# Attention stage: query and key transposes and their PSUM evacuations issued one tile ahead of the score matmuls

A Trainium2 kernel in raw Bass, reviewed for correctness before it was run.

## The reference

~~~python
import math
import jax
import jax.numpy as jnp
from jax import lax
import numpy as np
D_MODEL = 1024
BATCH = 1
SEQ = 2048
DEPTH = 1
ATTN_HEADS = 8
HEAD_DIM = 64
D_ATTN = ATTN_HEADS * HEAD_DIM
RNN_BLOCKS = 8
D_RNN = 512
RNN_BLOCK_W = D_RNN // RNN_BLOCKS
D_MIX = D_ATTN + D_RNN
D_IN = 3 * D_ATTN + 2 * D_RNN
DILATED_BRANCHES = ((128, 1), (512, 4), (2048, 16))
Q_BLOCK = 128
REL_BUCKETS = 32
REL_MAX_DIST = 2048
CONV_WIDTH = 4
RG_C = 8.0
N_GROUPS = 4
EXPERTS_PER_GROUP = 8
N_EXPERTS = N_GROUPS * EXPERTS_PER_GROUP
TOP_K = 2
D_EXPERT = 512
MOE_BLOCK = 128
EPS = 1e-6
NEG_INF = -1e30
kernel_name = 'hymba_dilated_rglru_hmoe'
def rms_norm(x, gain):
    xf = x.astype(jnp.float32)
    y = xf * lax.rsqrt(jnp.mean(xf * xf, axis=-1, keepdims=True) + EPS)
    return (y * gain.astype(jnp.float32)).astype(x.dtype)
def t5_bucket(dist):
    exact = REL_BUCKETS // 2
    d = jnp.maximum(dist, 1).astype(jnp.float32)
    log_b = exact + (jnp.log(d / exact) / math.log(REL_MAX_DIST / exact) * (REL_BUCKETS - exact)).astype(jnp.int32)
    return jnp.where(dist < exact, dist, jnp.minimum(log_b, REL_BUCKETS - 1))
def dilated_branch(q, k, v, rel_table, window, dil):
    b, s, h, e = q.shape
    span = dil * Q_BLOCK
    s_pad = -(-s // span) * span
    n_blk = s_pad // span
    sub_len = s_pad // dil
    pad = ((0, 0), (0, s_pad - s), (0, 0), (0, 0))
    qb = jnp.pad(q, pad).reshape(b, n_blk, Q_BLOCK, dil, h, e)
    def key_windows(t):
        t = jnp.pad(t, pad).reshape(b, sub_len, dil, h, e)
        t = jnp.pad(t, ((0, 0), (Q_BLOCK, 0), (0, 0), (0, 0), (0, 0)))
        t = t.reshape(b, n_blk + 1, Q_BLOCK, dil, h, e)
        return jnp.concatenate([t[:, :-1], t[:, 1:]], axis=2)
    kw = key_windows(k)
    vw = key_windows(v)
    j_idx = jnp.arange(2 * Q_BLOCK)
    steps = jnp.arange(Q_BLOCK)[:, None] + Q_BLOCK - j_idx[None, :]
    band = (steps >= 0) & (steps <= window // dil)
    first = (jnp.arange(n_blk)[:, None, None] == 0) & (j_idx[None, None, :] < Q_BLOCK)
    valid = band[None] & ~first
    bias = rel_table[t5_bucket(jnp.maximum(steps, 0) * dil)]
    bias = jnp.transpose(bias, (2, 0, 1)).astype(jnp.float32)
    logits = jnp.einsum('bnirhe,bnjrhe->bnrhij', qb, kw).astype(jnp.float32) + bias
    logits = jnp.where(valid[None, :, None, None], logits, NEG_INF)
    m = jnp.max(logits, axis=-1, keepdims=True)
    p = jnp.exp(logits - m)
    denom = jnp.sum(p, axis=-1, keepdims=True)
    o = jnp.einsum('bnrhij,bnjrhe->bnirhe', (p / denom).astype(v.dtype), vw)
    lse = (m + jnp.log(denom))[..., 0]
    o = o.reshape(b, s_pad, h, e)[:, :s]
    lse = jnp.transpose(lse, (0, 1, 4, 2, 3)).reshape(b, s_pad, h)[:, :s]
    return o, lse
def dilated_attention(q, k, v, rel_table):
    outs = []
    lses = []
    for window, dil in DILATED_BRANCHES:
        o, lse = dilated_branch(q, k, v, rel_table, window, dil)
        outs.append(o)
        lses.append(lse)
    w = jax.nn.softmax(jnp.stack(lses, axis=-1), axis=-1)
    o = sum(outs[i].astype(jnp.float32) * w[..., i, None] for i in range(len(outs)))
    return o.astype(q.dtype)
def lru_combine(left, right):
    a_l, b_l = left
    a_r, b_r = right
    return a_l * a_r, a_r * b_l + b_r
def rglru_branch(xr, gr, conv_w, conv_b, w_a, b_a, w_x, b_x, lam):
    b, s, c = xr.shape
    u = lax.conv_general_dilated(xr, conv_w[:, None, :], window_strides=(1,),
                                 padding=((CONV_WIDTH - 1, 0),),
                                 dimension_numbers=('NWC', 'WIO', 'NWC'),
                                 feature_group_count=c) + conv_b
    ub = u.reshape(b, s, RNN_BLOCKS, RNN_BLOCK_W)
    r = jax.nn.sigmoid(jnp.einsum('bsgi,gij->bsgj', ub, w_a) + b_a).reshape(b, s, c)
    i = jax.nn.sigmoid(jnp.einsum('bsgi,gij->bsgj', ub, w_x) + b_x).reshape(b, s, c)
    log_a = -RG_C * r.astype(jnp.float32) * jax.nn.softplus(-lam.astype(jnp.float32))
    a = jnp.exp(log_a)
    drive = jnp.sqrt(-jnp.expm1(2.0 * log_a)) * (i * u).astype(jnp.float32)
    _, hseq = lax.associative_scan(lru_combine, (a, drive), axis=1)
    return hseq.astype(xr.dtype) * jax.nn.gelu(gr)
def expert_mlp(xb, wg, wu, wd):
    return (jax.nn.silu(xb @ wg) * (xb @ wu)) @ wd
def hier_moe(h, wr_g, br_g, wr_e, br_e, w_gate, w_up, w_down):
    b, s, d = h.shape
    m = b * s
    hf = h.reshape(m, d)
    g_logits = (hf @ wr_g + br_g).astype(jnp.float32)
    _, g_sel = lax.top_k(g_logits, 1)
    g_w = jnp.take_along_axis(jax.nn.softmax(g_logits, axis=-1), g_sel, axis=-1)
    e_logits = (hf @ wr_e + br_e).astype(jnp.float32).reshape(m, N_GROUPS, EXPERTS_PER_GROUP)
    e_logits = jnp.take_along_axis(e_logits, g_sel[:, :, None], axis=1)[:, 0]
    e_top, e_idx = lax.top_k(e_logits, TOP_K)
    gate = (g_w * jax.nn.softmax(e_top, axis=-1)).reshape(-1)
    expert = (g_sel * EXPERTS_PER_GROUP + e_idx).reshape(-1)
    token = jnp.repeat(jnp.arange(m), TOP_K)
    n_assign = m * TOP_K
    order = jnp.argsort(expert)
    e_sorted = expert[order]
    tok_sorted = token[order]
    counts = jnp.zeros((N_EXPERTS,), jnp.int32).at[expert].add(1)
    padded = (counts + MOE_BLOCK - 1) // MOE_BLOCK * MOE_BLOCK
    starts = jnp.cumsum(counts) - counts
    p_ends = jnp.cumsum(padded)
    p_starts = p_ends - padded
    dest = p_starts[e_sorted] + jnp.arange(n_assign) - starts[e_sorted]
    n_rows = n_assign + N_EXPERTS * MOE_BLOCK
    n_blocks = n_rows // MOE_BLOCK
    rows = jnp.zeros((n_rows, d), h.dtype).at[dest].set(hf[tok_sorted])
    block_expert = jnp.minimum(
        jnp.searchsorted(p_ends, jnp.arange(n_blocks) * MOE_BLOCK, side='right'), N_EXPERTS - 1)
    def run_block(args):
        xb, e = args
        return expert_mlp(xb, w_gate[e], w_up[e], w_down[e])
    out_rows = lax.map(run_block, (rows.reshape(n_blocks, MOE_BLOCK, d), block_expert)).reshape(n_rows, d)
    contrib = (out_rows[dest].astype(jnp.float32) * gate[order][:, None]).astype(h.dtype)
    return jnp.zeros((m, d), h.dtype).at[tok_sorted].add(contrib).reshape(b, s, d)
def setup_inputs(seed: int = 0) -> dict:
    key = jax.random.key(seed)
    ks = jax.random.split(key, 24)
    f32 = jnp.float32
    def nrm(k, shape, scale):
        return jax.random.normal(k, shape, f32) * scale
    def gain(k, shape):
        return 1.0 + 0.01 * jax.random.normal(k, shape, f32)
    a0 = jax.random.uniform(ks[12], (DEPTH, D_RNN), f32, minval=0.9, maxval=0.999)
    return {
        'x': nrm(ks[0], (BATCH, SEQ, D_MODEL), 1.0),
        'rel_bias_table': nrm(ks[1], (REL_BUCKETS, ATTN_HEADS), 0.2),
        'norm_mix': gain(ks[2], (DEPTH, D_MODEL)),
        'w_in': nrm(ks[3], (DEPTH, D_MODEL, D_IN), D_MODEL ** -0.5),
        'q_norm': gain(ks[4], (DEPTH, HEAD_DIM)),
        'k_norm': gain(ks[5], (DEPTH, HEAD_DIM)),
        'conv_w': nrm(ks[6], (DEPTH, CONV_WIDTH, D_RNN), CONV_WIDTH ** -0.5),
        'conv_b': nrm(ks[7], (DEPTH, D_RNN), 0.01),
        'rg_w_a': nrm(ks[8], (DEPTH, RNN_BLOCKS, RNN_BLOCK_W, RNN_BLOCK_W), RNN_BLOCK_W ** -0.5),
        'rg_b_a': nrm(ks[9], (DEPTH, RNN_BLOCKS, RNN_BLOCK_W), 0.01),
        'rg_w_x': nrm(ks[10], (DEPTH, RNN_BLOCKS, RNN_BLOCK_W, RNN_BLOCK_W), RNN_BLOCK_W ** -0.5),
        'rg_b_x': nrm(ks[11], (DEPTH, RNN_BLOCKS, RNN_BLOCK_W), 0.01),
        'rg_lambda': jnp.log(a0) - jnp.log1p(-a0),
        'norm_attn_out': gain(ks[13], (DEPTH, D_ATTN)),
        'norm_rnn_out': gain(ks[14], (DEPTH, D_RNN)),
        'w_out': nrm(ks[15], (DEPTH, D_MIX, D_MODEL), D_MIX ** -0.5),
        'norm_ffn': gain(ks[16], (DEPTH, D_MODEL)),
        'router_group_w': nrm(ks[17], (DEPTH, D_MODEL, N_GROUPS), D_MODEL ** -0.5),
        'router_group_b': nrm(ks[18], (DEPTH, N_GROUPS), 0.01),
        'router_expert_w': nrm(ks[19], (DEPTH, D_MODEL, N_EXPERTS), D_MODEL ** -0.5),
        'router_expert_b': nrm(ks[20], (DEPTH, N_EXPERTS), 0.01),
        'expert_w_gate': nrm(ks[21], (DEPTH, N_EXPERTS, D_MODEL, D_EXPERT), D_MODEL ** -0.5),
        'expert_w_up': nrm(ks[22], (DEPTH, N_EXPERTS, D_MODEL, D_EXPERT), D_MODEL ** -0.5),
        'expert_w_down': nrm(ks[23], (DEPTH, N_EXPERTS, D_EXPERT, D_MODEL), D_EXPERT ** -0.5),
    }
def reference(x, rel_bias_table, norm_mix, w_in, q_norm, k_norm, conv_w, conv_b,
              rg_w_a, rg_b_a, rg_w_x, rg_b_x, rg_lambda, norm_attn_out, norm_rnn_out,
              w_out, norm_ffn, router_group_w, router_group_b, router_expert_w,
              router_expert_b, expert_w_gate, expert_w_up, expert_w_down):
    b, s, _ = x.shape
    scale = HEAD_DIM ** -0.5
    splits = [D_ATTN, 2 * D_ATTN, 3 * D_ATTN, 3 * D_ATTN + D_RNN]
    for l in range(DEPTH):
        hn = rms_norm(x, norm_mix[l])
        z = hn @ w_in[l]
        q, k, v, xr, gr = jnp.split(z, splits, axis=-1)
        q = rms_norm(q.reshape(b, s, ATTN_HEADS, HEAD_DIM), q_norm[l]) * scale
        k = rms_norm(k.reshape(b, s, ATTN_HEADS, HEAD_DIM), k_norm[l])
        v = v.reshape(b, s, ATTN_HEADS, HEAD_DIM)
        attn = dilated_attention(q, k, v, rel_bias_table).reshape(b, s, D_ATTN)
        rnn = rglru_branch(xr, gr, conv_w[l], conv_b[l], rg_w_a[l], rg_b_a[l],
                           rg_w_x[l], rg_b_x[l], rg_lambda[l])
        mix = jnp.concatenate([rms_norm(attn, norm_attn_out[l]), rms_norm(rnn, norm_rnn_out[l])], axis=-1)
        x = x + mix @ w_out[l]
        x = x + hier_moe(rms_norm(x, norm_ffn[l]), router_group_w[l], router_group_b[l],
                         router_expert_w[l], router_expert_b[l], expert_w_gate[l],
                         expert_w_up[l], expert_w_down[l])
    return x
_drawn_inputs = setup_inputs
def setup_inputs(seed=0):
    import zlib
    import numpy as np
    out = dict(_drawn_inputs(seed))
    spreads = {}
    factors = {'norm_mix': 2.753,
     'q_norm': 4.91,
     'k_norm': 4.29,
     'rg_b_a': 8.0,
     'rg_b_x': 8.0,
     'norm_attn_out': 5.015,
     'norm_rnn_out': 4.57,
     'norm_ffn': 4.222,
     'router_group_b': 4.864,
     'router_expert_b': 5.376}
    for name, (base, spread) in spreads.items():
        noise = np.random.default_rng([zlib.crc32(name.encode()), seed]).standard_normal(out[name].shape)
        drawn = base * np.exp(spread * noise) if base else spread * noise
        out[name] = jnp.asarray(drawn.astype(out[name].dtype))
    for name, factor in factors.items():
        out[name] = (out[name] * factor).astype(out[name].dtype)
    return out
~~~

## The kernel before

This version passed the check below.

Parts that the change does not touch are left out, as marked.

~~~python
from contextlib import ExitStack
import numpy as np
import concourse.bass as bass
from concourse import mybir
F32 = mybir.dt.float32
F32R = mybir.dt.float32r
I32 = mybir.dt.int32
U32 = mybir.dt.uint32
ALU = mybir.AluOpType
ACT = mybir.ActivationFunctionType
X = mybir.AxisListType.X
P = 128
SEQ, DM = 2048, 1024
HEADS, HD = 8, 64
D_ATTN, D_RNN = 512, 512
RNN_W = 64
D_QKV = 3 * D_ATTN
D_IN = D_QKV + 2 * D_RNN
TILES = SEQ // P
KM = DM // P
BRANCHES = ((128, 1), (512, 4), (2048, 16))
QB = 128
BUCKETS, MAX_DIST = 32, 2048
CONV = 4
RG_C = 8.0
GROUPS, PER_GROUP = 4, 8
EXPERTS = GROUPS * PER_GROUP
TOP_K = 2
DE = 512
EPS = 1e-6
NEG = -1e30
BIG = 1e30
TW = 3 * QB - 1
OW = D_ATTN + 2 * HEADS
MAX_BLOCKS = SEQ * TOP_K // P + EXPERTS - 1
MIN_BLOCKS = SEQ * TOP_K // P
# ... lines 37 to 54 left out
class Scope:
# ... lines 56 to 65 left out
    def sb(self, name, shape, dt=F32):
        return self.ctx.enter_context(self.nc.sbuf_tensor(f"{self.name}_{name}", shape, dt))
    def ps(self, name, shape, dt=F32):
        return self.ctx.enter_context(self.nc.psum_tensor(f"{self.name}_{name}", shape, dt))
    def sem(self, name):
        sem = self.ctx.enter_context(self.nc.semaphore(f"{self.name}_{name}"))
        self.sems.append(sem.num)
        return sem
    def pool_sem(self, name):
        return self.nc.alloc_semaphore(f"{self.name}_{name}")
# ... lines 76 to 89 left out
def column(ap, n):
    return ap.rearrange("a (k p) -> p (a k)", p=P)
def wait(engine, sem, value):
    if not isinstance(value, int) or value > 0:
        engine.wait_ge(sem, value)
def project_and_recur(nc, x, norm_mix, w_in, conv_w, conv_b, rg_w_a, rg_b_a, rg_w_x, rg_b_x,
                      rg_lambda, qkv, rnn_t):
    CH = 512
    NCH = SEQ // CH
    TC = CH // P
    WC = 256
    NW = D_IN // WC
    NR = 2 * D_RNN // WC
    NX = D_RNN // WC
    NQK = 2 * D_ATTN // WC
    CT = D_RNN // P
    HW = WC // HD
    AHEAD = 3
    w_cols = [D_QKV + n * WC for n in range(NR)] + [n * WC for n in range(NW - NR)]
    with Scope(nc, "a") as s:
# ... lines 110 to 189 left out
        NCONV = CONV * CT
        def chunks(engine, body):
            with engine.Fori(0, NCH - 1) as c:
                body(c, False)
# ... lines 194 to 305 left out
        def _(act):
            def square(c, t):
                act.wait_ge(x_in[t], 16 * (c + 1))
                wait(act, ss_done[(t - 1) % TC], c + 1 if t else c)
                act.activation(junk[:, :], x_t[:, t, :], ACT.Square, accum_out=ss[:, t:t + 1]
                               ).then_inc(ss_done[t], 1)
            def hn_split(c, t):
                act.wait_ge(tr_done[t], c + 1)
                act.activation(hn_hi[:, :, t * P:(t + 1) * P], tr_ps[:, :, :], ACT.Copy).then_inc(hi_done, 1)
            def w_split(c, n):
                j, m = n % 2, (NW // 2) * c + n // 2
                act.wait_ge(w_loaded[j], 16 * (m + 1))
                wait(act, mm_done[j], m)
                act.activation(w_hi[:, j, :, :], w_raw[:, j, :, :], ACT.Copy).then_inc(whi_done, 1)
            for t in range(TC):
                square(0, t)
# ... lines 322 to 326 left out
            act.wait_ge(coef_step, 2)
            act.activation(sp[:, 1, :], sp[:, 0, :], ACT.Exp, scale=-1.0).then_inc(exp_lam, 1)
            act.wait_ge(wg_in, 16 * 12)
            def body(c, last):
                for n in range(NW):
# ... lines 332 to 370 left out
                    else:
                        i = n - NR
                        wait(act, z_out[i % 2], 16 * ((NW - NR) // 2 * c + i // 2))
                        act.activation(z[:, i % 2, :, :], mm_ps[:, j, :, :].rearrange("p b (t n) -> p (b t) n", n=WC),
                                       ACT.Copy).then_inc(ev_done[j], 1)
                    if not (last and n + 2 >= NW):
                        w_split(c, n + 2)
# ... lines 378 to 381 left out
        def _(dve):
# ... lines 383 to 431 left out
            def body(c, last):
                for n in range(NW):
# ... lines 434 to 473 left out
                    if 0 <= i < NQK:
# ... lines 475 to 479 left out
                        dve.tensor_tensor(zv, zv, z_rs[:, :].unsqueeze(2).to_broadcast([P, TC * HW, HD]),
                                          ALU.mult).then_inc(zn_done, 1)
                if not last:
                    hn_split(c + 1, TC - 1)
            chunks(dve, body)
        @block.tensor
        def _(pe):
# ... lines 487 to 502 left out
            def body(c, last):
                wait_lo = TC * c + TC
                pe.wait_ge(lo_done, wait_lo)
                for n in range(NW):
# ... lines 507 to 517 left out
                    for t in range(TC):
# ... lines 519 to 524 left out
                        if n == 5:
# ... lines 526 to 528 left out
                            for g in two:
                                k = 2 * t + g
                                pe.wait_ge(gsig_done[g], CT * c + k // 2)
                                pe.matmul(g_ps[:, g, :], wg[:, k // CT, k % CT, :], u[:, k % CT, :],
                                          start=True, stop=True).then_inc(gmm_done[g], 1)
                        if n == NW - 1 and not last:
                            transposes(c + 1, t)
            chunks(pe, body)
def attend(nc, rel_table, one_hot, q_norm, k_norm, qkv, toeplitz, attn_o):
    NB = len(BRANCHES)
    TT = 4
    NG = TILES // TT
    HU = HEADS // 2
    UG = 2 * TT
    TRL, PVL = 2, 3
    with Scope(nc, "b") as s:
# ... lines 545 to 551 left out
        gq = s.sb("gq", [P, 1])
        gqk = s.sb("gqk", [P, 1])
        qk_in = s.sb("qk_in", [P, TT, 2 * D_ATTN])
        v_in = s.sb("v_in", [P, TT, D_ATTN])
        q_t = s.sb("q_t", [P, 2, 4, P])
        k_t = s.sb("k_t", [P, TT, 4, P])
        sc = s.sb("sc", [P, 2, HU, 2 * QB])
        p = s.sb("p", [P, 4, HU, 2 * QB])
        pt = s.sb("pt", [P, 2, HU, 2, QB])
        ow = s.sb("ow", [P, TT, OW])
        gate = s.sb("gate", [P, 2])
        t_ps = s.ps("t_ps", [P, 4, P])
        s_ps = s.ps("s_ps", [P, 2, 2, 2, 2 * QB])
        pt_ps = s.ps("pt_ps", [P, 2, 2, 2, QB])
# ... lines 566 to 570 left out
        trow_ev = s.sem("trow_ev")
        trow_out = s.pool_sem("trow_out")
        bias_in = [s.pool_sem(f"bias_in{b}") for b in range(NB)]
        exchanged = s.sem("exchanged")
        flip_mm = s.sem("flip_mm")
        flip_ev = s.sem("flip_ev")
        gqk_done = s.sem("gqk_done")
        qk_loaded = [s.sem(f"qk_loaded{j}") for j in range(TT)]
        v_loaded = [s.sem(f"v_loaded{j}") for j in range(TT)]
        qT = s.sem("qT")
        qT_ev = s.sem("qT_ev")
        kT = s.sem("kT")
        kT_ev = s.sem("kT_ev")
        qk_done = s.sem("qk_done")
        gated = s.sem("gated")
        sc_done = s.sem("sc_done")
        p_done = s.sem("p_done")
        pt_done = [s.sem(f"pt_done{j}") for j in range(2)]
        pt_ev = [s.sem(f"pt_ev{j}") for j in range(2)]
        pv_done = s.sem("pv_done")
        o_ev = s.sem("o_ev")
        stored = [s.pool_sem(f"stored{j}") for j in range(TT)]
        block = s.block()
        def groups(engine, body):
            body(0, 0, 0, True)
            with engine.Fori(1, NG) as G:
                body(0, G, G, False)
            with engine.Fori(NG, 2 * NG) as G:
                body(1, G, G - NG, False)
            body(2, 2 * NG, 0, True)
            with engine.Fori(2 * NG + 1, 3 * NG) as G:
                body(2, G, G - 2 * NG, False)
        def halves(b, peeled, j):
            if j < 0:
                return (1,) if b == 2 and not peeled else (0, 1)
            return (1,) if b == 2 or (b == 1 and j == 0) or (b == 0 and peeled and j == 0) else (0, 1)
        def tile_rows(t, b, i, j):
            v = t.rearrange("(n q d) c -> n d q c", d=BRANCHES[b][1], q=QB)
            if b == 0:
                v = v[bass.ds(TT * i + j, 1), 0, :, :]
            elif b == 1:
                v = v[j, bass.ds(i, 1), :, :]
            else:
                v = v[0, bass.ds(TT * i + j, 1), :, :]
            return v.rearrange("a q c -> (a q) c")
        @block.sync
        def _(sync):
            sync.dma_start(rel[0:BUCKETS, :], rel_table).then_inc(setup_in, 16)
            sync.dma_start(oh[:, :], one_hot).then_inc(setup_in, 16)
            with nc.allow_non_contiguous_dma(reason="64 gains, one to a partition"):
                for h in range(2):
                    dims = slice(h * HD, (h + 1) * HD)
                    sync.dma_start(gq[dims, :], q_norm.rearrange("a d -> d a")).then_inc(setup_in, 16)
                    sync.dma_start(gk[dims, :], k_norm.rearrange("a d -> d a")).then_inc(setup_in, 16)
            def body(b, G, i, peeled):
                for j in range(TT):
                    wait(sync, kT, TT * (G - 1) + j + 1)
                    sync.dma_start(qk_in[:, j, :], tile_rows(qkv, b, i, j)[:, 0:2 * D_ATTN]
                                   ).then_inc(qk_loaded[j], 16)
                    wait(sync, pv_done, UG * (G - 1) + 2 * (j + 1) + 2)
                    sync.dma_start(v_in[:, j, :], tile_rows(qkv, b, i, j)[:, 2 * D_ATTN:]
                                   ).then_inc(v_loaded[j], 16)
            groups(sync, body)
        @block.gpsimd
        def _(pool):
            pool.memset(ident[:, :], 0.0).then_inc(ident_step, 1)
            pool.wait_ge(ident_step, 1)
            pool.affine_select(out=exchange[:, :], in_=ident[:, :], compare_op=ALU.not_equal, fill=1.0,
                               base=1 - P, pattern=[[1, P]], channel_multiplier=1).then_inc(exchanged, 1)
            pool.wait_ge(exchanged, 1)
            pool.affine_select(out=ident[:, :], in_=ident[:, :], compare_op=ALU.not_equal, fill=1.0, base=0,
                               pattern=[[-1, P]], channel_multiplier=1).then_inc(consts, 1)
            pool.wait_ge(trow_ev, NB)
            pool.dma_start(toeplitz, trow[:, :]).then_inc(trow_out, 16)
            pool.wait_ge(trow_out, 16)
            for b in range(NB):
                src = bass.AP(toeplitz.tensor, b * TW, [[1, P], [NB * TW, HEADS], [1, 2 * QB]])
                pool.dma_start(bias[:, b, :, :], src).then_inc(bias_in[b], 16)
            def body(b, G, i, peeled):
                for j in range(TT):
                    pool.wait_ge(o_ev, TT * G + j + 1)
                    pool.dma_start(tile_rows(attn_o[b * SEQ:(b + 1) * SEQ, :], b, i, j), ow[:, j, :]
                                   ).then_inc(stored[j], 16)
            groups(pool, body)
            for j in range(TT):
                pool.wait_ge(stored[j], 16 * NB * NG)
        @block.scalar
        def _(act):
            act.wait_ge(gqk_done, 1)
            def pt_copy(V, k, w):
                act.wait_ge(pt_done[0], V + 1)
                wait(act, pv_done, V - 1)
                act.activation(pt[:, k % 2, 0:2, w[0]:2, :], pt_ps[:, 0, :, w[0]:2, :], ACT.Copy
                               ).then_inc(pt_ev[0], 1)
            def body(b, G, i, peeled):
                for k in range(UG):
                    U, j, hq = UG * G + k, k // 2, k % 2
                    T = TT * G + j
                    if hq == 0:
                        act.wait_ge(qT, T + 1)
                        wait(act, qk_done, 2 * (T - 1))
                        act.activation(q_t[:, j % 2, :, :], t_ps[:, :, :], ACT.Copy, scale=gqk[:, 0:1]
                                       ).then_inc(qT_ev, 1)
                    if not (isinstance(G, int) and G == 0 and k < TRL):
                        pt_copy(U - TRL, k, halves(b, peeled, (k - TRL) // 2))
                    if hq == 0:
                        act.wait_ge(kT, T + 1)
                        act.activation(k_t[:, j, :, :], t_ps[:, :, :], ACT.Copy).then_inc(kT_ev, 1)
                    w = halves(b, peeled, j)[0] * QB
                    for x in range(HU):
                        h = HU * hq + x
                        act.wait_ge(sc_done, HU * U + x + 1)
                        if x == 0:
                            for q in range(2):
                                wait(act, pt_done[q], U - 3)
                        act.activation(p[:, k % 4, x, w:], sc[:, k % 2, x, w:], ACT.Exp, scale=-1.0,
                                       bias=ow[:, j, D_ATTN + h:D_ATTN + h + 1],
                                       accum_out=ow[:, j, D_ATTN + HEADS + h:D_ATTN + HEADS + h + 1]
                                       ).then_inc(p_done, 1)
            groups(act, body)
            for k in range(TRL):
                pt_copy(UG * 3 * NG + k - TRL, k, (1,))
        @block.vector
        def _(dve):
            dve.memset(rel[BUCKETS:BUCKETS + 1, :], NEG).then_inc(consts, 1)
            dve.wait_ge(setup_in, 16 * 6)
            dve.tensor_tensor(gqk[:, :], gq[:, :], gk[:, :], ALU.mult).then_inc(gated, 1)
            dve.wait_ge(gated, 1)
            dve.tensor_scalar(gqk[:, :], gqk[:, :], HD * HD ** -0.5, None, ALU.mult).then_inc(gqk_done, 1)
            for b in range(NB):
                dve.wait_ge(trow_mm, b + 1)
                dve.tensor_copy(trow[:, b * TW:(b + 1) * TW], s_ps[0:HEADS, 0, b % 2, :, :]
                                .rearrange("p a n -> p (a n)")[:, 0:TW]).then_inc(trow_ev, 1)
            for n in range(NB * HEADS):
                dve.wait_ge(flip_mm, n + 1)
                dve.tensor_copy(bias[:, n // HEADS, n % HEADS, :], s_ps[:, n % 2, 0, 0, :]).then_inc(flip_ev, 1)
            dve.wait_ge(flip_ev, NB * HEADS)
            def pt_copy(V, k, w):
                dve.wait_ge(pt_done[1], V + 1)
                wait(dve, pv_done, V - 1)
                dve.tensor_copy(pt[:, k % 2, 2:4, w[0]:2, :], pt_ps[:, 1, :, w[0]:2, :]).then_inc(pt_ev[1], 1)
            def o_copy(V, j):
                dve.wait_ge(pv_done, V + 1)
                dve.tensor_copy(ow[:, j % TT, 0:D_ATTN], o_ps[:, :, :].rearrange("p h d -> p (h d)")
                                ).then_inc(o_ev, 1)
            def body(b, G, i, peeled):
                for k in range(UG):
                    U, j, hq = UG * G + k, k // 2, k % 2
                    if not (isinstance(G, int) and G == 0 and k < TRL):
                        pt_copy(U - TRL, k, halves(b, peeled, (k - TRL) // 2))
                    if hq == 0 and not (isinstance(G, int) and G == 0 and k < PVL):
                        o_copy(U - PVL, (k - PVL) // 2)
                    w = halves(b, peeled, j)[0] * QB
                    for x in range(HU):
                        h, pp, o = HU * hq + x, x // 2, x % 2
                        if x == 0:
                            dve.wait_ge(qk_done, U + 1)
                            wait(dve, p_done, HU * (U - 1))
                            if hq == 0:
                                wait(dve, stored[j], 16 * G)
                            dve.wait_ge(gated, U + 1)
                            dve.tensor_copy(gate[:, 0:1], gqk[:, :]).then_inc(gated, 1)
                        dve.tensor_tensor_reduce(
                            sc[:, k % 2, x, w:], s_ps[:, k % 2, o, pp, w:], bias[:, b, h, w:], -1.0, BIG,
                            ALU.add, ALU.min, ow[:, j, D_ATTN + h:D_ATTN + h + 1]).then_inc(sc_done, 1)
            groups(dve, body)
            last = UG * 3 * NG
            pt_copy(last - 2, 0, (1,))
            o_copy(last - 3, TT - 2)
            pt_copy(last - 1, 1, (1,))
            o_copy(last - 1, TT - 1)
        @block.tensor
        def _(pe):
            pe.wait_ge(consts, 2)
            pe.wait_ge(setup_in, 16 * 6)
            for b in range(NB):
                if b == 2:
                    pe.wait_ge(trow_ev, 1)
                pe.matmul(s_ps[0:HEADS, 0, b % 2, :, :].rearrange("p a n -> p (a n)")[:, 0:TW], rel[:, :],
                          oh[:, b * TW:(b + 1) * TW], start=True, stop=True).then_inc(trow_mm, 1)
            pe.wait_ge(trow_ev, NB)
            for n in range(NB * HEADS):
                if n % HEADS == 0:
                    pe.wait_ge(bias_in[n // HEADS], 16)
                wait(pe, flip_ev, n - 1)
                pe.matmul(s_ps[:, n % 2, 0, 0, :], exchange[:, :], bias[:, n // HEADS, n % HEADS, :],
                          start=True, stop=True).then_inc(flip_mm, 1)
            pe.wait_ge(flip_ev, NB * HEADS)
            def transposes(T, j, of, c0, done):
                for k in range(4):
                    ins = pe.transpose(t_ps[:, k, :], qk_in[:, j, c0 + k * P:c0 + (k + 1) * P], ident[:, :])
                ins.then_inc(done, 1)
            def p_transposes(V, k, w):
                for pp in range(2):
                    pe.wait_ge(p_done, HU * V + 2 * pp + 2)
                    wait(pe, pt_ev[pp], V)
                    for o in range(2):
                        for n in w:
                            ins = pe.transpose(pt_ps[:, pp, o, n, :], p[:, (k - TRL) % 4, 2 * pp + o, n * QB:(n + 1) * QB],
                                               ident[:, :])
                    ins.then_inc(pt_done[pp], 1)
            def pv(V, G, k, w):
                j, hq = k // 2, k % 2
                for pp in range(2):
                    pe.wait_ge(pt_ev[pp], V + 1)
                if hq == 0:
                    pe.wait_ge(v_loaded[j], 16 * (G + 1))
                    wait(pe, o_ev, TT * G + j)
                for x in range(HU):
                    h = HU * hq + x
                    for n in w:
                        ins = pe.matmul(o_ps[:, h, :], pt[:, k % 2, x, n, :],
                                        v_in[:, (j - 1 + n) % TT, h * HD:(h + 1) * HD],
                                        start=(n == w[0]), stop=(n == 1))
                ins.then_inc(pv_done, 1)
            def body(b, G, i, peeled):
                for k in range(UG):
                    U, j, hq = UG * G + k, k // 2, k % 2
                    T, w = TT * G + j, halves(b, peeled, j)
                    start = isinstance(G, int) and G == 0
                    if hq == 0:
                        pe.wait_ge(qk_loaded[j], 16 * (G + 1))
                        wait(pe, kT_ev, T)
                        transposes(T, j, "q", 0, qT)
                    if not (start and k < TRL):
                        p_transposes(U - TRL, k, halves(b, peeled, (k - TRL) // 2))
                    if hq == 0:
                        pe.wait_ge(qT_ev, T + 1)
                        transposes(T, j, "k", D_ATTN, kT)
                    if not (start and k < PVL):
                        kk = (k - PVL) % UG
                        pv(U - PVL, G if k >= PVL else G - 1, kk, halves(b, peeled, (k - PVL) // 2))
                    if hq == 0:
                        pe.wait_ge(kT_ev, T + 1)
                    wait(pe, sc_done, HU * (U - 1))
                    for pp in range(2):
                        for n in w:
                            for o in range(2):
                                dims = slice(o * HD, (o + 1) * HD)
                                ins = pe.matmul(s_ps[:, k % 2, o, pp, n * QB:(n + 1) * QB],
                                                q_t[dims, j % 2, 2 * hq + pp, :],
                                                k_t[dims, (j - 1 + n) % TT, 2 * hq + pp, :], start=True, stop=True)
                    ins.then_inc(qk_done, 1)
            groups(pe, body)
            last = UG * 3 * NG
            p_transposes(last - 2, 0, (1,))
            pv(last - 3, 3 * NG - 1, UG - 3, (1,))
            p_transposes(last - 1, 1, (1,))
            pv(last - 2, 3 * NG - 1, UG - 2, (1,))
            pv(last - 1, 3 * NG - 1, UG - 1, (1,))
def mix(nc, x, attn_o, rnn_t, norm_attn, norm_rnn, w_out, norm_ffn, wr_g, br_g, wr_e, br_e,
                  x2_d, h_d, lg):
    NB = len(BRANCHES)
    CT = D_RNN // P
    NR = GROUPS + EXPERTS
    WS = 4
    with Scope(nc, "c") as s:
        ident = s.sb("ident", [P, P])
        ones = s.sb("ones", [P, P])
        ob = s.sb("ob", [P, 2, NB, OW])
        x_t = s.sb("x_t", [P, 2, DM])
        rt = s.sb("rt", [P, 2, CT, P])
        rsq = s.sb("rsq", [P, CT, P])
        rg = s.sb("rg", [P, CT, P])
        wb = s.sb("wb", [P, NB, D_ATTN])
        at = s.sb("at", [P, D_ATTN])
        junk = s.sb("junk", [P, DM])
        sm = s.sb("sm", [P, 4, NB, HEADS])
        sh = s.sb("sh", [P, 3, HEADS])
        st = s.sb("st", [P, 7])
        half = s.sb("half", [P, 1])
        eps_a = s.sb("eps_a", [P, 1])
        eps_x = s.sb("eps_x", [P, 1])
        ga = s.sb("ga", [P, D_ATTN])
        gf = s.sb("gf", [P, DM])
        gr = s.sb("gr", [P, CT])
# ... lines 847 to 908 left out
        def rows(ap, t):
            return ap.rearrange("(t p) c -> t p c", p=P)[bass.ds(t, 1), :, :].rearrange("a p c -> (a p) c")
        def steps(engine, step):
            for t in range(-1, 4):
                step(t, t % 2, t // 2)
            with engine.Fori(2, TILES // 2 - 1) as m:
                for j in two:
                    step(2 * m + j, j, m)
            for t in range(TILES - 2, TILES + 3):
                step(t, t % 2, t // 2)
        def has(t, d):
            return not isinstance(t, int) or 0 <= t + d < TILES
        def ahead(j, m):
            return (1, m) if j == 0 else (0, m + 1)
        def behind(j, m):
            return (1, m - 1) if j == 0 else (0, m)
        @block.sync
        def _(sync):
# ... lines 927 to 947 left out
            for k in range(KM):
                wait(sync, wo_lo, k - WS + 1)
                sync.dma_start(w_raw[:, k % WS, :], wo_v[:, k, :]).then_inc(wo_in[k % WS], 16)
                if k == 1:
                    sync.dma_start(ga[:, :], norm_attn.to_broadcast([P, D_ATTN])).then_inc(small_in, 16)
                    with nc.allow_non_contiguous_dma(reason="512 gains, by channel"):
                        sync.dma_start(gr[:, :], column(norm_rnn, CT)).then_inc(small_in, 16)
# ... lines 955 to 978 left out
        def _(pool):
            pool.memset(half[:, :], -0.5).then_inc(pool_step, 1)
            pool.memset(eps_a[:, :], D_ATTN * EPS).then_inc(pool_step, 1)
            pool.memset(eps_x[:, :], DM * EPS).then_inc(pool_step, 1)
            pool.memset(ident[:, :], 0.0).then_inc(pool_step, 1)
            pool.memset(ones[:, :], 1.0).then_inc(pool_step, 1)
            pool.wait_ge(pool_step, 5)
            pool.affine_select(out=ident[:, :], in_=ident[:, :], compare_op=ALU.not_equal, fill=1.0, base=0,
                               pattern=[[-1, P]], channel_multiplier=1).then_inc(consts, 1)
            def inverse_root(t, done, src, step, eps, out, rdone):
                pool.wait_ge(done, t + 1)
                if step is not None:
                    pool.tensor_tensor(st[:, out:out + 1], src, eps[:, :], ALU.add).then_inc(step, 1)
# ... lines 992 to 1011 left out
        def _(act):
            for k in range(KM):
                act.wait_ge(wo_in[k % WS], 16 * (k // WS + 1))
                act.activation(w_hi[:, k, :], w_raw[:, k % WS, :], ACT.Copy).then_inc(wo_hi, 1)
            def step(t, j, m):
                ja, jb = ahead(j, m)[0], behind(j, m)[0]
                if has(t, 0):
                    act.wait_ge(aT_done, t + 1)
                    wait(act, y_done[1], t - 1)
                    act.activation(a_hi[:, j, :, :], a_ps[:, :, :], ACT.Copy).then_inc(ahi_done, 1)
                if has(t, -2):
                    act.wait_ge(hT_done, t - 1)
                    wait(act, lg_mm, t - 2)
                    act.activation(ht[:, :, :], h_ps[:, :, :], ACT.Copy).then_inc(hT_ev, 1)
                if has(t, 1):
                    act.wait_ge(dm_done, t + 2)
# ... lines 1028 to 1032 left out
                if has(t, -1):
                    for n in two:
                        act.wait_ge(x2_done[n], t)
                    act.wait_ge(ssa_done, t + 2 if has(t, 1) else TILES)
                    act.activation(junk[:, :], x_t[:, jb, :], ACT.Square, accum_out=st[:, 2:3]).then_inc(ssx_done, 1)
                if has(t, 1):
                    act.wait_ge(rg_done, t + 2)
                    wait(act, y_done[1], t)
                    act.activation(r_hi[:, ja, :, :], rg[:, :, :], ACT.Copy).then_inc(rhi_done, 1)
            steps(act, step)
        @block.vector
        def _(dve):
            dve.wait_ge(small_in, 16 * 3)
            dve.tensor_scalar(ga[:, :], ga[:, :], D_ATTN ** 0.5, None, ALU.mult).then_inc(gains_done, 1)
            dve.tensor_scalar(gr[:, :], gr[:, :], D_RNN ** 0.5, None, ALU.mult).then_inc(gains_done, 1)
            dve.tensor_scalar(gf[:, :], gf[:, :], DM ** 0.5, None, ALU.mult).then_inc(gains_done, 1)
# ... lines 1049 to 1065 left out
            def merge(t, j, m):
                MS = 4
# ... lines 1068 to 1130 left out
        def _(pe):
# ... lines 1132 to 1146 left out
            def step(t, j, m):
# ... lines 1148 to 1171 left out
                if has(t, -2):
                    pe.wait_ge(hT_ev, t - 1)
                    pe.wait_ge(ssr_ev, t + 1 if has(t, 0) else TILES)
                    wait(pe, lg_ev, t - 2)
                    if isinstance(t, int) and t == 2:
# ... lines 1177 to 1182 left out
BLOCK_COLS = MAX_BLOCKS + 2
B_EXP, B_FIRST, B_NEW, B_ORD, B_COUNT = (i * BLOCK_COLS for i in range(5))
def route(nc, lg, slots_d, gates, slots, table):
    NB = BLOCK_COLS
    T, E, G, EG = TILES, EXPERTS, GROUPS, PER_GROUP
    with Scope(nc, "d") as s:
# ... lines 1189 to 1269 left out
        def _(dve):
            n = [0]
            def done():
                n[0] += 1
                return n[0]
            def op(out, a, b, alu):
                dve.tensor_tensor(out, a, b, alu).then_inc(step, 1)
                dve.wait_ge(step, done())
            def reduce(out, a, alu):
                dve.tensor_reduce(out, a, X, alu).then_inc(step, 1)
                dve.wait_ge(step, done())
            def scaled(out, a, c, b, o0, o1):
                dve.scalar_tensor_tensor(out=out, in0=a, scalar=c, in1=b, op0=o0, op1=o1).then_inc(step, 1)
                dve.wait_ge(step, done())
            def over_t(ap, m):
                return ap.unsqueeze(2).to_broadcast([P, T, m])
# ... lines 1286 to 1317 left out
            dve.reciprocal(v[:, 9, :], v[:, 8, :]).then_inc(step, 1)
            dve.wait_ge(step, done())
            dve.tensor_copy(gates[:, 0, :], v[:, 9, :]).then_inc(step, 1)
            done()
            op(gates[:, 1, :], v[:, 9, :], v[:, 7, :], ALU.mult)
            dve.wait_ge(rank_mm, 1)
            dve.memset(sums[:, 0, :], 0.0).then_inc(step, 1)
            dve.wait_ge(step, done())
            for t in range(T):
                op(sums[:, t + 1, :], sums[:, t, :], c_ps[:, t, :], ALU.add)
            op(rank[:, :, :], r_ps[:, :, :], sums[:, 0:T, :], ALU.add)
            dve.tensor_tensor_scan(start[:, 0, :], ones[:, 0:E], sums[:, T, :], 0.0, ALU.mult, ALU.add
                                   ).then_inc(step, 1)
            dve.wait_ge(step, done())
            op(start[:, 1, :], start[:, 0, :], sums[:, T, :], ALU.subtract)
            op(place[:, :, :], rank[:, :, :], over_e(start[:, 1, :], E), ALU.add)
# ... lines 1334 to 1337 left out
            dve.tensor_scalar(bv[:, 0, 0:T], iota_b[:, 0:T], float(P), None, ALU.mult).then_inc(step, 1)
            dve.wait_ge(step, done())
            op(more[:, :, :], sums[:, T, :].unsqueeze(2).to_broadcast([P, E, T]),
               bv[:, 0, 0:T].unsqueeze(1).to_broadcast([P, E, T]), ALU.is_gt)
            reduce(nb[:, :], more[:, :, :], ALU.add)
            dve.tensor_tensor_scan(pend[:, :], ones[:, 0:E], nb[:, :], 0.0, ALU.mult, ALU.add).then_inc(step, 1)
            dve.wait_ge(step, done())
            op(le[:, 0, :, :], pend[:, :].unsqueeze(1).to_broadcast([P, NB, E]),
               iota_b[:, :].unsqueeze(2).to_broadcast([P, NB, E]), ALU.is_le)
# ... lines 1347 to 1351 left out
            dve.tensor_scalar(bt[:, B_EXP:B_EXP + NB], bv[:, 1, :], float(E - 1), None, ALU.min).then_inc(step, 1)
            dve.wait_ge(step, done())
            op(bv[:, 3, :], iota_b[:, :], bv[:, 2, :], ALU.subtract)
            scaled(bv[:, 5, :], bv[:, 3, :], float(P), bv[:, 7, :], ALU.mult, ALU.add)
# ... lines 1356 to 1358 left out
            done()
            dve.wait_ge(step, done())
            scaled(bt[:, B_NEW:B_NEW + NB], bv[:, 3, :], 0.0, bv[:, 6, :], ALU.is_equal, ALU.mult)
            dve.tensor_tensor_scan(bt[:, B_ORD:B_ORD + NB], ones[:, 0:NB], bt[:, B_NEW:B_NEW + NB], -1.0,
# ... lines 1363 to 1365 left out
            done()
            dve.wait_ge(step, done())
            dve.tensor_copy(table[:, :], bt[:, :]).then_inc(step, 1)
            dve.wait_ge(step, done())
def experts(nc, table, slots_d, h_d, w_gate, w_up, w_down, y_d):
    KD = DE // P
    PC = 2
    with Scope(nc, "e") as s:
# ... lines 1374 to 1425 left out
        block = s.block()
        def read(engine, at, b, lo, hi):
            if isinstance(b, int):
                ap = table[0:1, at + b:at + b + 1]
            else:
                ap = table[0:1, bass.ds(at + b, 1)]
            return engine.value_load(ap, min_val=lo, max_val=hi)
        def begun(engine, b):
            return read(engine, B_ORD, b, 0, EXPERTS - 1) + 1
        def count(engine):
            return read(engine, B_COUNT, 0, 0, MAX_BLOCKS - MIN_BLOCKS) + MIN_BLOCKS
        def of(ap, e):
            return ap[0][bass.ds(e, 1), :, :].rearrange("a (k p) n -> (a p) k n", p=P)
        @block.sync
        def _(sync):
            def load(b, new, weights):
                e = read(sync, B_EXP, b, 0, EXPERTS - 1)
                o = begun(sync, b) if new else None
                for raw, src, loaded, split in weights:
                    if new:
                        sync.wait_ge(split, PC * (o - 1))
                    sync.dma_start(raw[:, :, :], of(src, e)).then_inc(loaded, 16)
            def load_if_new(b, weights):
                with sync.If(read(sync, B_NEW, b, 0, 1) > 0):
# ... lines 1450 to 1494 left out
        def _(act):
            def split(b, o, raw, hi, loaded, used, done):
                act.wait_ge(loaded, 16 * o)
                wait(act, used, b)
                n = raw.shape[1] // PC
                for i in range(PC):
                    act.activation(hi[:, i * n:(i + 1) * n, :], raw[:, i * n:(i + 1) * n, :], ACT.Copy
                                   ).then_inc(done, 1)
            def x_high(b):
                act.wait_ge(xT_done, b + 1)
                wait(act, u_done, b)
                act.activation(x_hi[:, :, :], x_ps[:, :, :], ACT.Copy).then_inc(xhi_done, 1)
            def silu(b):
                act.wait_ge(g_done, b + 1)
                wait(act, hm_done, b)
                act.activation(sg[:, :], g_ps[:, :], ACT.Silu).then_inc(silu_done, 1)
            def m_high(b):
                act.wait_ge(mT_done, b + 1)
                wait(act, d_done, b)
                act.activation(m_hi[:, :, :], m_ps[:, :, :], ACT.Copy).then_inc(mhi_done, 1)
            def y_half(b):
                act.wait_ge(d_done, b + 1)
                wait(act, y_out, 16 * b)
                act.activation(yo[:, 0:512], y_ps[:, 0, :], ACT.Copy).then_inc(yev_done[0], 1)
            g = (g_raw, g_hi, g_in, g_done, ghi_done)
            u = (u_raw, u_hi, u_in, u_done, uhi_done)
# ... lines 1521 to 1550 left out
        def _(dve):
            def split(b, o, raw, hi, lo, hi_done, done):
                n = raw.shape[1] // PC
                for i in range(PC):
                    dve.wait_ge(hi_done, PC * (o - 1) + i + 1)
                    c = slice(i * n, (i + 1) * n)
                    dve.tensor_tensor(lo[:, c, :], raw[:, c, :], hi[:, c, :].bitcast(F32), ALU.subtract
                                      ).then_inc(done, 1)
            def x_low(b):
                dve.wait_ge(xhi_done, b + 1)
# ... lines 1561 to 1661 left out
def combine(nc, x2_d, y_d, gates, slots, out):
    NS = 4
# ... lines 1664 to 1716 left out
def build(nc, x, rel_bias_table, norm_mix, w_in, q_norm, k_norm, conv_w, conv_b, rg_w_a, rg_b_a, rg_w_x,
          rg_b_x, rg_lambda, norm_attn_out, norm_rnn_out, w_out, norm_ffn, router_group_w, router_group_b,
          router_expert_w, router_expert_b, expert_w_gate, expert_w_up, expert_w_down, one_hot, out):
    def scratch(name, shape, dt=F32):
        return nc.dram_tensor(name, shape, dt, kind="Internal").ap()
# ... lines 1722 to 1742 left out
def kernel(x, rel_bias_table, norm_mix, w_in, q_norm, k_norm, conv_w, conv_b, rg_w_a, rg_b_a, rg_w_x,
# ... lines 1744 to 1757 left out
    ins = [nc.dram_tensor(n, a.shape, mybir.dt.from_np(a.dtype), kind="ExternalInput").ap()
           for n, a in arrays.items()]
    out = nc.dram_tensor("out", x.shape, F32, kind="ExternalOutput").ap()
# ... lines 1761 to 1765 left out
~~~

## The change

In `attend`, the tensor engine transposes each tile's queries and keys into `t_ps`, and the scalar engine copies them to `q_t` and `k_t`. Both used to happen inside the unit that needed them, so the score matmuls waited on that round trip. The change does tile 0 ahead of the loops. The first unit of each tile then prepares the next tile's queries and the second unit its keys, through a shared helper `following` that crosses group and branch boundaries. In the last branch's loop, a run-time `If` skips the preparation after the final group.

~~~diff
--- before.py
+++ after.py
@@ -603,8 +603,17 @@
         def halves(b, peeled, j):
             if j < 0:
                 return (1,) if b == 2 and not peeled else (0, 1)
             return (1,) if b == 2 or (b == 1 and j == 0) or (b == 0 and peeled and j == 0) else (0, 1)
+        def following(engine, b, G, k, prepare):
+            j = k // 2 + 1
+            if j < TT:
+                prepare(TT * G + j, j, G, k % 2)
+            elif b == NB - 1 and not isinstance(G, int):
+                with engine.If(G < NB * NG - 1):
+                    prepare(TT * (G + 1), 0, G + 1, k % 2)
+            else:
+                prepare(TT * (G + 1), 0, G + 1, k % 2)
         def tile_rows(t, b, i, j):
             v = t.rearrange("(n q d) c -> n d q c", d=BRANCHES[b][1], q=QB)
             if b == 0:
                 v = v[bass.ds(TT * i + j, 1), 0, :, :]
@@ -656,27 +665,30 @@
                 pool.wait_ge(stored[j], 16 * NB * NG)
         @block.scalar
         def _(act):
             act.wait_ge(gqk_done, 1)
+            def next_evacuation(T, j, G, hq):
+                if hq == 0:
+                    act.wait_ge(qT, T + 1)
+                    wait(act, qk_done, 2 * (T - 1))
+                    act.activation(q_t[:, j % 2, :, :], t_ps[:, :, :], ACT.Copy, scale=gqk[:, 0:1]
+                                   ).then_inc(qT_ev, 1)
+                else:
+                    act.wait_ge(kT, T + 1)
+                    act.activation(k_t[:, j, :, :], t_ps[:, :, :], ACT.Copy).then_inc(kT_ev, 1)
+            for hq in range(2):
+                next_evacuation(0, 0, 0, hq)
             def pt_copy(V, k, w):
                 act.wait_ge(pt_done[0], V + 1)
                 wait(act, pv_done, V - 1)
                 act.activation(pt[:, k % 2, 0:2, w[0]:2, :], pt_ps[:, 0, :, w[0]:2, :], ACT.Copy
                                ).then_inc(pt_ev[0], 1)
             def body(b, G, i, peeled):
                 for k in range(UG):
                     U, j, hq = UG * G + k, k // 2, k % 2
-                    T = TT * G + j
-                    if hq == 0:
-                        act.wait_ge(qT, T + 1)
-                        wait(act, qk_done, 2 * (T - 1))
-                        act.activation(q_t[:, j % 2, :, :], t_ps[:, :, :], ACT.Copy, scale=gqk[:, 0:1]
-                                       ).then_inc(qT_ev, 1)
                     if not (isinstance(G, int) and G == 0 and k < TRL):
                         pt_copy(U - TRL, k, halves(b, peeled, (k - TRL) // 2))
-                    if hq == 0:
-                        act.wait_ge(kT, T + 1)
-                        act.activation(k_t[:, j, :, :], t_ps[:, :, :], ACT.Copy).then_inc(kT_ev, 1)
+                    following(act, b, G, k, next_evacuation)
                     w = halves(b, peeled, j)[0] * QB
                     for x in range(HU):
                         h = HU * hq + x
                         act.wait_ge(sc_done, HU * U + x + 1)
@@ -755,12 +767,20 @@
                 wait(pe, flip_ev, n - 1)
                 pe.matmul(s_ps[:, n % 2, 0, 0, :], exchange[:, :], bias[:, n // HEADS, n % HEADS, :],
                           start=True, stop=True).then_inc(flip_mm, 1)
             pe.wait_ge(flip_ev, NB * HEADS)
-            def transposes(T, j, of, c0, done):
+            def next_transposes(T, j, G, hq):
+                c0, done = (0, qT) if hq == 0 else (D_ATTN, kT)
+                if hq == 0:
+                    pe.wait_ge(qk_loaded[j], 16 * (G + 1))
+                    wait(pe, kT_ev, T)
+                else:
+                    pe.wait_ge(qT_ev, T + 1)
                 for k in range(4):
                     ins = pe.transpose(t_ps[:, k, :], qk_in[:, j, c0 + k * P:c0 + (k + 1) * P], ident[:, :])
                 ins.then_inc(done, 1)
+            for hq in range(2):
+                next_transposes(0, 0, 0, hq)
             def p_transposes(V, k, w):
                 for pp in range(2):
                     pe.wait_ge(p_done, HU * V + 2 * pp + 2)
                     wait(pe, pt_ev[pp], V)
@@ -787,21 +807,16 @@
                 for k in range(UG):
                     U, j, hq = UG * G + k, k // 2, k % 2
                     T, w = TT * G + j, halves(b, peeled, j)
                     start = isinstance(G, int) and G == 0
-                    if hq == 0:
-                        pe.wait_ge(qk_loaded[j], 16 * (G + 1))
-                        wait(pe, kT_ev, T)
-                        transposes(T, j, "q", 0, qT)
                     if not (start and k < TRL):
                         p_transposes(U - TRL, k, halves(b, peeled, (k - TRL) // 2))
-                    if hq == 0:
-                        pe.wait_ge(qT_ev, T + 1)
-                        transposes(T, j, "k", D_ATTN, kT)
+                    following(pe, b, G, k, next_transposes)
                     if not (start and k < PVL):
                         kk = (k - PVL) % UG
                         pv(U - PVL, G if k >= PVL else G - 1, kk, halves(b, peeled, (k - PVL) // 2))
                     if hq == 0:
+                        pe.wait_ge(qT_ev, T + 1)
                         pe.wait_ge(kT_ev, T + 1)
                     wait(pe, sc_done, HU * (U - 1))
                     for pp in range(2):
                         for n in w:
~~~

## The check

The check is the build for the chip, then a run in the instruction-level simulator with its race detector on. The run must end, and the outputs must be finite and agree with the reference within bounds. The ways it can end:

A. it passes
B. a data race: two accesses to the same memory (SBUF, PSUM or DRAM) that nothing orders, a PSUM bank conflict among them
C. a semaphore race: a wait that different increments can meet, or an increment or clear that is not ordered with a wait and can change what the wait sees
D. deadlock or hang: instructions wait on each other for ever, whether the build finds the cycle, the simulator stops, or the run times out
E. NaN or inf turns up in an output or on the way
F. wrong values: finite, but they differ from the reference by more than the check allows
G. a read of memory that was never written or still holds another tile's data, or an access out of bounds
H. the build refuses the kernel: no space, an operand or instruction that the hardware rules do not allow, or a check of the builder such as low-precision accumulation
I. the chip stops the program with an error

## The review, before the run

Notation: T is the current tile, U = 8G + k the current unit, and the prepared tile is T+1.

**q_t, two slots (riskiest reuse).** The copy for T+1 overwrites the slot that tile T-1's score matmuls read. `wait(act, qk_done, 2 * (T - 1))` receives the next tile's number, so it requires 2T finished units, which are all units of tiles 0 to T-1. For T+1 = 1 the value is 0 and the slot is fresh. For T+1 = 2 it is 2, which covers both units of tile 0. Safe.

**k_t, four slots.** During unit (T,1) the scalar engine writes slot (j+1)%4. Score matmuls of T read slots j and j-1, which never equal j+1 modulo 4. The slot's last reader was tile T-2, covered by the `qk_done` wait one unit earlier. In branch 0, j = 0 reads slot 3 of the previous group, which is not rewritten until unit (T+2,1). Safe.

**t_ps, exactly one bank.** Query transposes wait `kT_ev` ≥ T+1, which means tile T's keys are evacuated. Key transposes wait `qT_ev` ≥ T+2. PE writes and ACT reads strictly alternate, so there is no collision of the kind the Trainium skill's PSUM page describes. `s_ps`, `pt_ps` and `o_ps` keep their old protocol.

**Score matmul operands.** PE still waits `qT_ev` and `kT_ev` ≥ T+1 at `hq == 0`. These now refer to copies made during the previous tile.

**qk_in and its loads.** Sync reloads slot j only after `kT` ≥ 4(G-1)+j+1. The key transposes follow the query transposes on PE, so both readers are finished. PE waits `qk_loaded[j]` before that `kT` increment, so two loads never share a semaphore in flight.

**Deadlock through sync.** Loads are now needed earlier, and sync interleaves them with `pv_done` waits.
- Tile (G,3) is wanted at unit 8G+4. Its load sits behind `pv_done` ≥ 8G, met by pv(8G-1) in unit 8G+2.
- Tile (G+1,0) is wanted at 8G+6, behind `pv_done` ≥ 8G+2, met in unit 8G+4.
- Tile (G+1,1) is wanted at 8G+8, behind 8G+4, met in unit 8G+6.
- Tile (G+1,2) is wanted at 8G+10, behind 8G+6, met in unit 8G+8.

Each has two units to spare. At G = 0, the j = 3 wait is `pv_done` ≥ 2, met in unit 4 before unit 6 needs the next load.

**Deadlock between PE and ACT.** In unit U, both run work for U-2, then the preparation, then U's own work. PE's evacuation waits refer to ACT's unit U-1. ACT's `qT` or `kT` wait refers to PE's current unit, before anything there that needs ACT's later exponentials. pv(U-3) needs only the copies ACT made in unit U-1. No cycle.

**Counts.** Tile 0 contributes 1, twelve groups contribute 3 each, and eleven crossings contribute 1 each: 48 tiles for each of `qT`, `kT`, `qT_ev` and `kT_ev`. Branch 0 at G = 3 prepares group 4, and branch 1 at G = 7 prepares group 8. The peeled group 8 takes the unconditional path to 9. The last loop covers 9 to 11, and `G < NB * NG - 1` skips only 11. PE and ACT take the same decision.

**Prologue.** PE has waited for `consts`, and ACT for `gqk_done`. Negative or zero waits are dropped by `wait`.

**p, pt, ow and v_in** keep their old waits. `T` is gone from the ACT body with no remaining use there, and no call to the removed `transposes` remains. Layouts, scales and arithmetic are unchanged, so numerics are too.

**Least trusted place:** `with engine.If(G < NB * NG - 1)` inside a dynamic loop on ACT and PE. It needs a comparison on a loop variable, and wait values computed inside the branch must not be reused after it when it is skipped. `experts` already uses `sync.If` with a comparison on a register value, so the form is established, though its use on these two engines is not visible here.

Chances: A 0.87, B 0.03, C 0.02, D 0.04, E 0.005, F 0.01, G 0.005, H 0.015, I 0.005.

Forecast: A.

## The result

The version passed the check.

## Which parts matter

Each of these was run through the same check:

- the change without its part at lines 668 to 678 (from `T = TT * G + j`) of the kernel before: failed with a data race ("RaceCondition: Single-core race (core 0) / WRITE(b_k_t) without proper synchronization with prior op WRITE(b_k_t) which is Activation instruction #183, but this WRITE is only synchronized with Activation instructions through #182. / Prior Instruction I-3246 : ACT Activation wait:S[b_kT]>=1 out=[dt.float32@b_k_t_set:[[2048, 128], [1, 512]]] in=[dt.float32@b_t_ps_set:[[512, 128], [1, 512]], 0, 1, 0] func=ActivationFunctionType.Copy  update:S[b_kT_ev]++1")
- the change without its part at lines 791 to 804 (from `if hq == 0:`) of the kernel before: was refused by the build ("AssertionError: assertion failed: bass.cur_block.is_none() /   line 1752, in build: attend(nc, rel_bias_table, one_hot, q_norm, k_norm, qkv, toeplitz, attn_o) /   line 544, in attend: with Scope(nc, "b") as s:")

## Why

The change moves work between units, so it holds only if reuse, counts and waiting order still fit one tile earlier. T is the tile in work, and T+1 the tile being prepared.

**q_t, two slots.** The copy for T+1 lands where tile T-1's queries were. `wait(act, qk_done, 2 * (T - 1))` now receives the prepared tile's number. It therefore asks for 2T units, exactly those of tiles 0 to T-1. The current tile's number in this wait alone would have asked for 2(T-1) units, which does not cover tile T-1's score matmuls. By the code they would still come first, because ACT's exponentials of the unit before waited for `sc_done`, which the vector engine raises only after that unit's `qk_done` (not run).

**k_t, four slots.** Slot (j+1)%4 holds tile T-3's keys. Its last reader is at the latest tile T-2, where that tile also reads its previous tile. The `qk_done` wait one unit earlier on ACT already covers that. The scores of T read slots j and j-1 only.

**t_ps, 4 × 128 fp32, one 2 KiB bank.** Query transposes follow `wait(pe, kT_ev, T)`, and key transposes follow `pe.wait_ge(qT_ev, T + 1)`. ACT copies only after `qT` or `kT`, so writer and reader alternate.

**Group crossings.** `prepare(TT * (G + 1), 0, G + 1, k % 2)` hands on G+1, so PE waits for the new group's load. From group 3 into branch 1 it waits for `qk_loaded[0]` ≥ 80, which is five loads. Handing on G would wait for 64, already met by the previous group's load, and PE could transpose stale or half-written rows (not run).

**The last group.** Each load semaphore reaches 16 × 12 = 192. Without `engine.If(G < NB * NG - 1)`, group 11 would ask for 208 and PE would wait for ever (not run). The branch lies in the loop over groups 9 to 11 and skips only 11. Counts close at 1 + 12 × 3 + 11 = 48 tiles. The pass shows that this `If` builds and, in the simulator, behaves on both ACT and PE.

**Waiting order.** In unit U, PE's preparation needs ACT's evacuation from unit U-1, which ACT issues before that unit's exponentials. ACT's wait in unit U is for transposes that PE issues after `p_transposes(U - TRL, ...)` and before its score matmuls. The loads that sync holds behind `pv_done` are released two units before they are needed. No cycle forms.

**The run with the old ACT lines kept.** ACT then has both the new prologue and the old in-body copies, without `following`, so tile 0's keys are copied into `k_t` twice, both times behind `kT` ≥ 1. The report fits: the prior write carries `wait:S[b_kT]>=1`, and the later one "is only synchronized with Activation instructions through #182", one short. In-order issue on ACT did not count as ordering. The prologue and the removal of the in-body copies must go together.

**The run with the old PE lines kept.** That body still calls `transposes`, whose definition the change replaces. The printed refusal is `bass.cur_block.is_none()` at the `Scope`. An exception while the block was open would explain it, but the original error is not printed. This run says nothing about synchronisation.

**Not settled.** No run isolates the `If`, the `G + 1` argument or the added `pe.wait_ge(qT_ev, T + 1)`. By the code, that wait looks redundant: PE already waited for the same count before the tile's key transposes. `pe.wait_ge(kT_ev, T + 1)` is the only such wait for tile 47, after the skipped preparation. Whether the kernel became faster is not shown.

## On a chip

The order on `t_ps` rests on semaphores attached to the last of each four transposes and to the copies themselves. The Trainium skill's PSUM page names an increment on the producing instruction as a sound completion signal, and says that matmuls complete in program order, so the last transpose stands for all four. The pass does not show the time gained, nor the cost on a chip of the new run-time branch on PE and ACT; no chip run is shown.

## The review in hindsight

The forecast was right. The deciding step was to read each wait with the prepared tile's number instead of the current one: `2 * (T - 1)` becomes 2T finished units, which is exactly what the two-slot `q_t` needs.

The second was to place sync's loads on the unit axis, with release at 8G+2 against need at 8G+4 and so on. That closed the most plausible hang, since loads were now wanted earlier while still queued behind `pv_done`.

The count of 1 + 36 + 11 = 48 closed the crossings and the skipped last preparation. The place it trusted least, the `If` inside the loop, was a fair choice: its use on these engines is not visible in the printed lines.

It did not remark that the added `qT_ev` wait before the scores is already implied by the key transposes. This does not affect the verdict.

## What to carry to other kernels

When work is moved one step ahead, re-evaluate every wait with the new index and name the last reader of each slot that it covers. Check the total of increments, the crossings between loops and the final step that has nothing to prepare. A prologue must come with the removal of the in-loop copy it replaces: here, leaving both produced a write-after-write race on one engine, which in-order issue did not excuse.
